# A change to a kernel

A Trainium2 kernel in raw Bass. Each change is traced through the code before it is run; then its result is given, and at the end why.

## The inputs

From the reference program:

~~~python
D_MODEL = 1024
BATCH = 1
SEQ = 256
DEPTH = 2
N_A_LAYERS = DEPTH // 2
N_B_LAYERS = DEPTH - N_A_LAYERS
LRU_WIDTH = D_MODEL
LRU_HEADS = 8
LRU_BLOCK = LRU_WIDTH // LRU_HEADS
CONV_WIDTH = 4
LRU_C = 8.0
ATTN_HEADS = 16
ATTN_HEAD_DIM = 64
ATTN_WIDTH = ATTN_HEADS * ATTN_HEAD_DIM
Q_BLOCK = 128
PEER_HEADS = 8
PEER_NKEYS = 128
PEER_EXPERTS = PEER_NKEYS * PEER_NKEYS
PEER_TOPK = 16
PEER_QDIM = 256
PEER_HALF = PEER_QDIM // 2
PEER_CHUNK = 128
PLE_DIM = 256
EPS = 1e-6
DEPTH_2 = 1
D_ATTN = D_MODEL // 2
HEAD_DIM_A = 64
N_HEADS_A = D_ATTN // HEAD_DIM_A
DILATED_PAIRS = ((128, 1), (512, 4), (2048, 16))
D_REC = D_MODEL - D_ATTN
HGRN_EXPAND = 128
N_HEADS_R = D_REC // HGRN_EXPAND
HEAD_DIM_R = D_REC // N_HEADS_R
HGRN_CHUNK = 32
D_FORGET = N_HEADS_R * HGRN_EXPAND
D_IN = 3 * D_ATTN + 2 * D_FORGET + 2 * D_REC
N_EXPERTS = 32
TOP_K = 4
D_FF = D_MODEL
SWIGLU_LIMIT = 7.0
SWIGLU_ALPHA = 1.702
MOE_BLOCK = 128
_drawn_inputs = setup_inputs
def setup_inputs(seed=0):
    out = dict(first_inputs(seed))
    for name, value in second_inputs(seed + 1).items():
        if name != "x":
            out[name + "_2"] = value
    return out
def setup_inputs(seed=0):
    import zlib
    import numpy as np
    out = dict(_drawn_inputs(seed))
    spreads = {}
    factors = {'a_b_r': 5.425,
     'a_b_i': 5.209,
     'norm_ffn': 2.799,
     'norm_ple': 4.641,
     'hgrn_lb_2': 3.028,
     'hgrn_norm_w_2': 2.674,
     'g_post_ffn_2': 3.97,
     'b_router_2': 2.669,
     'b_gu_2': 8.0,
     'b_down_2': 8.0}
    for name, (base, spread) in spreads.items():
        noise = np.random.default_rng([zlib.crc32(name.encode()), seed]).standard_normal(out[name].shape)
        drawn = base * np.exp(spread * noise) if base else spread * noise
        out[name] = __import__('jax').numpy.asarray(drawn.astype(out[name].dtype))
    for name, factor in factors.items():
        out[name] = (out[name] * factor).astype(out[name].dtype)
    return out
~~~

## The kernel

This version passes the check below. Parts that the changes do not touch are left out, as marked.

~~~python
from contextlib import ExitStack
import numpy as np
import concourse.bass as bass
from concourse import mybir
F32 = mybir.dt.float32
F32R = mybir.dt.float32r
U32 = mybir.dt.uint32
I32 = mybir.dt.int32
ALU = mybir.AluOpType
ACT = mybir.ActivationFunctionType
AX = mybir.AxisListType
P = 128
T = 256
TT = T // P
D = 1024
KC = D // P
EPS = 1e-6
HEADS = 16
PH = 8
NK = 128
TOPK = 16
E2 = 32
DIL_HEADS = 8
REC_HEADS = 4
CHUNK = 32
RING = 2
UNIT = 512
UNITS = 8
PARTS = 3
SLOT = 4096
NEG = -3.0e38
SC = 0.125
STREAM = (
# ... lines 34 to 40 left out
    ("moe", 6, ("D", "D", "D", "DAAA", "A", "A")),
)
BLOCK_TILES = 9
def stream_plan():
    first, ends, engine, nth, unit = {}, [], [], [], {}
    count = {"A": 0, "D": 0, "-": 0}
    for stage, slots, who in STREAM:
        first[stage] = len(ends)
        if stage.startswith(("peer_u", "peer_v")):
            unit[stage] = UNITS * 32 * len(unit)
        for s in range(slots):
            for e in (who[s] if isinstance(who, tuple) else who):
                count[e] += 1
                engine.append(e)
                nth.append(count[e])
            ends.append(len(engine))
    return first, ends, engine, nth, unit
VECS = ("norm_mix0", "norm_mix1", "kv_norm", "norm_ffn0", "norm_ffn1", "norm_ple0", "norm_ple1", "final_norm",
# ... lines 59 to 61 left out
V = {n: i for i, n in enumerate(VECS)}
C_MASK, C_TRI, C_ONES, C_NEG, C_CNT, C_REC, C_RESET = 0, 384, 512, 640, 1024, 1408, 1536
C_IOTA32, C_END = 1792, 1824
def constant_tables():
    k = np.arange(P)[:, None]
    q = np.arange(P)[None, :]
    one = np.ones((P, P), np.float32)
    strict = (k < q).astype(np.float32)
    mask = np.concatenate([strict, one, strict], 1)
    tri = (k > q).astype(np.float32)
    def count(q0, k0):
        d = (q0 + k) - (k0 + q)
        n = ((d >= 0) & (d <= 128)).astype(np.float32)
        n += ((d >= 0) & (d % 4 == 0) & (d <= 512))
        n += ((d >= 0) & (d % 16 == 0) & (d <= 2048))
        return n.astype(np.float32)
    cnt = np.concatenate([count(0, 0), count(128, 0), count(128, 128)], 1)
    neg = np.where(cnt > 0, 0.0, -1e30).astype(np.float32)
    rec = ((k // CHUNK == q // CHUNK) & (k <= q)).astype(np.float32)
    reset = np.tile((np.arange(T) % CHUNK != 0).astype(np.float32), (P, 1))
    iota = np.tile(np.arange(32, dtype=np.float32), (P, 1))
    small = np.concatenate([np.eye(P, dtype=np.float32), np.tile(np.arange(P, dtype=np.float32), (P, 1))], 1)
    late = np.concatenate([mask, tri, one, neg, cnt, rec, reset, iota], 1)
    assert late.shape[1] == C_END
    return small, late
def build(nc, d):
    FIRST, ENDS, TILE_ENGINE, TILE_NTH, FIRST_UNIT = stream_plan()
    SPLIT = {FIRST[k] + s: FIRST_UNIT[k] + UNITS * s for k in FIRST_UNIT for s in range(32)}
    def tile0(stage):
        s = FIRST[stage]
        return ENDS[s - 1] if s else 0
    with ExitStack() as ctx:
        def sb(name, shape, dt=F32):
            return ctx.enter_context(nc.sbuf_tensor(name, shape, dt))
        def sem(name):
            return ctx.enter_context(nc.semaphore(name))
        ring = sb("ring", [P, RING, SLOT])
        big = sb("big", [P, 32768])
        def region(at, *shape):
            n = int(np.prod(shape))
            v = big[:, at:at + n]
            if len(shape) == 2:
                return v.rearrange("p (a b) -> p a b", a=shape[0])
            if len(shape) == 3:
                return v.rearrange("p (a b c) -> p a b c", a=shape[0], b=shape[1])
            return v
# ... lines 108 to 115 left out
        ident = small[:, 0:P]
        iota = small[:, P:2 * P]
# ... lines 118 to 137 left out
        psum = ctx.enter_context(nc.psum_tensor("psum", [P, 8, 512], F32))
        def V8(name):
            return vecs[:, V[name], :]
        hs = region(0, TT, D)
# ... lines 142 to 165 left out
        late = region(12288, C_END)
# ... lines 167 to 200 left out
        bgu = region(4096, 2 * E2, 16)
        bdn = region(5120, D)
        wr = region(6144, KC, E2)
        br = region(6400, E2)
        rank = region(6464, TT, 66)
        G2 = region(6600, TT, 66)
        member = region(6740, TT, E2)
        G = region(6820, TT, E2)
        logit = region(6890, TT, E2)
        gT = region(6960, T)
        tk = region(7220, 64)
        tki = region(7290, 16).bitcast(U32)
        most = region(7310, E2)
        blocks = region(7350, 1).bitcast(I32)
        actT = region(8192, KC, P)
        xgT = region(9216, KC, P)
        S = region(10240, TT, P)
        SG = region(10496, TT, P)
        SGT = region(10752, T)
        Y = region(11008, D)
        xg = region(14336, 2, 2, P)
        sgm = region(14848, 2, 2, P)
        lin = region(15360, 2, 2, P)
        row2 = region(16384, D)
        acc = region(18432, TT, D)
        loaded = [sem(f"half_loaded{i}") for i in range(2 * RING)]
        half_done = sem("half_done")
# ... lines 228 to 232 left out
        tile_done = sem("tile_done")
        act_took = sem("act_took")
        dve_took = sem("dve_took")
# ... lines 236 to 260 left out
        moe_loaded, logits_done, gexp2_in, gexp2_out, g_ready, gT_done, gT_ready, bd_done, act_ready, sig_ready = [
            sem(f"moe_{n}") for n in ("loaded", "logits", "exp_in", "exp_out", "gates", "gates_turned", "gatesT",
                                      "bias_out", "act", "sigmoid")]
        blocks_ready, first_S, gather0_done, gather0_taken, S_ready, moe_done = [sem(f"moe_{n}") for n in (
            "blocks", "first_onehot", "gather0_done", "gather0_taken", "onehot", "done")]
        member_ready, ranks_done = sem("moe_member"), sem("moe_ranks")
# ... lines 267 to 269 left out
        def _(sp):
            sp.dma_start(h[:], d["x"][0].rearrange("(a p) d -> p a d", p=P)).then_inc(x_loaded, 16)
            def half(n, f, src, words=SLOT):
                at = f * words // 2
                sp.dma_start(ring[:, n % RING, at:at + words // 2], src[:, at:at + words // 2]).then_inc(
                    loaded[2 * (n % RING) + f], 16)
            def load(n, src, words=SLOT):
                b = n - RING
                for f in range(2):
                    if b in SPLIT:
                        sp.wait_ge(part_room, SPLIT[b] + UNITS // 2 * (f + 1) + PARTS - 1)
                    elif b >= 0 and f == 0:
                        sp.wait_ge(tile_done, ENDS[b])
                    half(n, f, src, words)
            def plain(stage, w):
                for s in range(w.shape[0]):
                    load(FIRST[stage] + s, w[s])
# ... lines 287 to 313 left out
            n0 = FIRST["moe"]
            w = d["moe"]
            for s in range(RING):
                load(n0 + s, w[0, s])
            sp.wait_ge(blocks_ready, 1)
            n = sp.value_load(blocks[0:1, 0:1], min_val=E2, max_val=2 * E2)
            def turn_of(s, i, src):
                sp.wait_ge(half_done, i * 6 + (s + 7))
                half(n0 + s, 0, src)
                sp.wait_ge(tile_done, i * BLOCK_TILES + ENDS[n0 + s])
                half(n0 + s, 1, src)
            with sp.Fori(0, n - 1) as i:
                for s in range(4):
                    turn_of(s, i, w[i % E2, s + 2])
                for s in range(4, 6):
                    turn_of(s, i, w[(i + 1) % E2, s - 4])
            for s in range(4):
                turn_of(s, n - 1, w[E2 - 1, s + 2])
# ... lines 332 to 335 left out
        def _(pe):
            def slot_in(n, extra=0, halves=(0, 1)):
                for f in halves:
                    pe.wait_ge(loaded[2 * (n % RING) + f], extra + 16 * (n // RING + 1))
                return ring[:, n % RING, :]
# ... lines 341 to 365 left out
            def turn(i, src=hs):
                pe.wait_ge(hs_ready, 2 * (i + 1))
                for b in range(4):
                    for k in range(2):
                        for t in range(TT):
                            c = (2 * b + k) * P
                            mm = pe.transpose(psum[:, 4 + b, k * T + t * P:k * T + (t + 1) * P],
                                              src[:, t, c:c + P], ident)
                    mm.then_inc(turned, 1)
# ... lines 375 to 381 left out
            pe.sem_inc(half_done, 6)
# ... lines 383 to 540 left out
            def spread(i):
                pe.wait_ge(diag_ready, i + 1)
                for k in range(KC):
                    mm = pe.matmul(psum[:, 4 + k // 4, (k % 4) * P:(k % 4 + 1) * P], late[:, C_ONES:C_ONES + P],
                                   diag[:, k, :], start=True, stop=True)
                mm.then_inc(row_done, 1)
# ... lines 547 to 643 left out
            pe.wait_ge(moe_loaded, 80)
# ... lines 645 to 656 left out
            pe.matmul(psum[:, 3, 2 * E2:3 * E2], ones, member[:, 0], start=True, stop=False)
            pe.matmul(psum[:, 3, 2 * E2:3 * E2], ones, member[:, 1], start=False, stop=True).then_inc(ranks_done, 1)
# ... lines 659 to 661 left out
            def gather(bank):
                for k in range(KC):
                    for t in range(TT):
                        mm = pe.matmul(psum[:, bank(k // 4), (k % 4) * P:(k % 4 + 1) * P], hs[:, t, k * P:(k + 1) * P],
                                       S[:, t, :], start=(t == 0), stop=(t == TT - 1))
                    if k % 4 == 3:
                        yield mm
            pe.wait_ge(first_S, 1)
            for mm in gather(lambda b: 5 + b):
                mm.then_inc(gather0_done, 1)
            pe.wait_ge(gather0_taken, 2)
# ... lines 673 to 676 left out
            def scatter(stop):
                for t in range(TT):
                    for c in range(2):
                        mm = pe.matmul(psum[:, 4 + 2 * t + c, :], SGT[:, t * P:(t + 1) * P], Y[:, c * 512:(c + 1) * 512],
                                       start=False, stop=stop, skip_group_check=True)
                return mm
            n0, m0 = FIRST["moe"], tile0("moe")
            n = pe.value_load(blocks[0:1, 0:1], min_val=E2, max_val=2 * E2)
            with pe.Fori(0, n) as i:
                def free(m):
                    j = m - m0
                    if j < 3:
                        pe.wait_ge(act_took, i * 5 + (TILE_NTH[m + 6] - 5))
                    elif TILE_ENGINE[m - 3] == "A":
                        pe.wait_ge(act_took, i * 5 + TILE_NTH[m - 3])
                    else:
                        pe.wait_ge(dve_took, i * 4 + TILE_NTH[m - 3])
                for s in range(4):
                    free(m0 + s)
                    for f in range(4):
                        if f % 2 == 0:
                            w = slot_in(n0 + s, i * 48, (f // 2,)).rearrange("p (g k f) -> p g k f", g=4, k=KC)
                        for k in range(KC):
                            mm = pe.matmul(psum[:, (m0 + s) % 3, f * P:(f + 1) * P], w[:, f, k, :],
                                           xgT[:, k, :], start=(k == 0), stop=(k == KC - 1))
                        if f == 1:
                            mm.then_inc(half_done, 1)
                    mm.then_inc(tile_done, 1)
                    if s == 0:
                        pe.wait_ge(act_took, i * 5 + (TILE_NTH[m0 + 8] - 5))
                        scatter(False)
                pe.wait_ge(S_ready, i + 1)
                free(m0 + 4)
                for t in range(TT):
                    mm = pe.transpose(psum[:, (m0 + 4) % 3, t * P:(t + 1) * P], SG[:, t, :], ident)
                mm.then_inc(tile_done, 1)
                free(m0 + 5)
                free(m0 + 6)
                for mm in gather(lambda b: (m0 + 5 + b) % 3):
                    mm.then_inc(tile_done, 1)
                pe.wait_ge(act_ready, i * 4 + 4)
                for s in range(4, 6):
                    m = m0 + 3 + s
                    free(m)
                    for k in range(KC):
                        if k % 4 == 0:
                            w = slot_in(n0 + s, i * 48, (k // 4,)).rearrange("p (k f) -> p k f", k=KC)
                        mm = pe.matmul(psum[:, m % 3, :], actT[:, k, :], w[:, k, :], start=(k == 0), stop=(k == KC - 1))
                        if k == 3:
                            mm.then_inc(half_done, 1)
                    mm.then_inc(tile_done, 1)
            pe.wait_ge(act_took, n * 5 + (TILE_NTH[m0 + 8] - 5))
# ... lines 729 to 731 left out
        def _(act):
            act.dma_start(small[:], d["small"]).then_inc(small_loaded, 16)
            act.dma_start(vecs[:], d["vecs"]).then_inc(small_loaded, 16)
            def tile_in(m, plus=0):
                act.wait_ge(tile_done, plus + (m + 1))
                return psum[:, m % 3, :]
            def root(i):
                act.wait_ge(var_ready, i + 1)
                act.activation(std[:], ms[:], ACT.Sqrt).then_inc(std_ready, 1)
            def two(x):
                return x.rearrange("p (a b) -> p a b", a=2)
# ... lines 743 to 916 left out
            for b in range(2):
                act.wait_ge(gather0_done, b + 1)
                act.activation(xgT[:, 4 * b:4 * b + 4, :], psum[:, 5 + b, :].rearrange("p (a b) -> p a b", a=4),
                               ACT.Copy).then_inc(gather0_taken, 1)
            m = tile0("moe")
            act.wait_ge(blocks_ready, 1)
            n = act.value_load(blocks[0:1, 0:1], min_val=E2, max_val=2 * E2)
            with act.Fori(0, n) as i:
                for s in range(4):
                    act.wait_ge(dve_took, i * 4 + TILE_NTH[m + s])
                    act.activation(sgm[:, s % 2], xg[:, s % 2], ACT.Sigmoid, scale=1.702).then_inc(sig_ready, 1)
                act.activation(SGT, tile_in(m + 4, i * BLOCK_TILES)[:, 0:T], ACT.Copy).then_inc(act_took, 1)
                for b in range(2):
                    act.activation(xgT[:, 4 * b:4 * b + 4, :],
                                   tile_in(m + 5 + b, i * BLOCK_TILES).rearrange("p (a b) -> p a b", a=4),
                                   ACT.Copy).then_inc(act_took, 1)
                for c in range(2):
                    act.activation(Y[:, c * 512:(c + 1) * 512], tile_in(m + 7 + c, i * BLOCK_TILES),
                                   ACT.Copy).then_inc(act_took, 1)
            root(10)
        @block.vector
        def _(dve):
            def tile_in(m, plus=0):
                dve.wait_ge(tile_done, plus + (m + 1))
                return psum[:, m % 3, :]
            def two(x):
                return x.rearrange("p (a b) -> p a b", a=2)
            def wide(v, n):
                return v.unsqueeze(2).to_broadcast([P, v.shape[1], n])
# ... lines 946 to 1248 left out
            def spread(i, vec, row=row):
                for k in range(KC):
                    j = dve.tensor_scalar(diag[:, k, :], ident, vec[:, k:k + 1], None, ALU.mult)
                j.then_inc(diag_ready, 1)
                dve.wait_ge(row_done, i + 1)
                dve.tensor_copy(row.rearrange("p (a b) -> p a b", a=2), psum[:, 4:6, :])
                dve.drain()
# ... lines 1256 to 1389 left out
            m = tile0("mix_out")
# ... lines 1391 to 1441 left out
            dve.drain()
# ... lines 1443 to 1455 left out
            dve.memset(rank[:, :, 2 * E2:66], -1.0)
            dve.memset(G2[:, :, 2 * E2:66], 0.0)
            for t in range(TT):
                dve.scalar_tensor_tensor(rank[:, t, 0:E2], ranks[:, t, :], 1.0, member[:, t, :], ALU.add, ALU.mult)
                dve.tensor_copy(G2[:, t, 0:E2], G[:, t, :])
                dve.tensor_copy(G2[:, t, E2:2 * E2], G[:, t, :])
            dve.tensor_reduce(most[:, 0:1], psum[:, 3, 2 * E2:3 * E2], AX.X, ALU.max)
            dve.drain()
            for t in range(TT):
                dve.tensor_scalar(rank[:, t, 0:E2], rank[:, t, 0:E2], -1.0, None, ALU.add)
            dve.tensor_scalar(most[:, 1:2], most[:, 0:1], P + 0.5, float(E2), ALU.is_gt, ALU.mult)
            dve.drain()
            for t in range(TT):
                dve.tensor_scalar(rank[:, t, E2:2 * E2], rank[:, t, 0:E2], -float(P), None, ALU.add)
            dve.tensor_scalar(most[:, 2:3], most[:, 1:2], float(E2), None, ALU.add)
            dve.drain()
            dve.tensor_copy(blocks, most[:, 2:3])
            for t in range(TT):
                dve.tensor_scalar(S[:, t, :], iota, rank[:, t, 0:1], None, ALU.is_equal)
            dve.wait_ge(gT_done, 1)
            dve.tensor_copy(gT[0:E2, :], psum[0:E2, 4, 0:T])
            dve.drain().then_inc(first_S, 1)
            dve.drain().then_inc(blocks_ready, 1)
            m = tile0("moe")
            rflat, gflat = (v.rearrange("p a b -> p (a b)") for v in (rank, G2))
            bflat = bgu.rearrange("p a b -> p (a b)")
            n = dve.value_load(blocks[0:1, 0:1], min_val=E2, max_val=2 * E2)
            with dve.Fori(0, n) as i:
                for s in range(4):
                    x = tile_in(m + s, i * BLOCK_TILES)
                    for f in range(2):
                        dve.tensor_scalar(xg[:, s % 2, f, :], x[:, f * P:(f + 1) * P],
                                          bflat[:, bass.ds(i * 16 + (2 * s + f), 1)], 7.0, ALU.add, ALU.min)
                    for f in range(2):
                        j = dve.tensor_scalar(lin[:, s % 2, f, :], x[:, (2 + f) * P:(3 + f) * P],
                                              bflat[:, bass.ds(i * 16 + (8 + 2 * s + f), 1)], 7.0, ALU.add, ALU.min)
                    j.then_inc(dve_took, 1)
                    dve.drain()
                    if s == 0:
                        for t in range(TT):
                            dve.tensor_scalar(S[:, t, :], iota, rflat[:, bass.ds(i + (t * 66 + 1), 1)], None, ALU.is_equal)
                            dve.tensor_scalar(SG[:, t, :], iota, rflat[:, bass.ds(i + t * 66, 1)],
                                              gflat[:, bass.ds(i + t * 66, 1)], ALU.is_equal, ALU.mult)
                        dve.drain().then_inc(S_ready, 1)
                    dve.tensor_scalar(lin[:, s % 2], lin[:, s % 2], -7.0, 1.0, ALU.max, ALU.add)
                    dve.drain()
                    dve.tensor_tensor(lin[:, s % 2], lin[:, s % 2], xg[:, s % 2], ALU.mult)
                    dve.drain()
                    dve.wait_ge(sig_ready, i * 4 + (s + 1))
                    dve.tensor_tensor(actT[:, 2 * s:2 * s + 2, :], lin[:, s % 2], sgm[:, s % 2], ALU.mult).then_inc(act_ready, 1)
# ... lines 1506 to 1513 left out
        def _(pool):
# ... lines 1515 to 1520 left out
            def lows(stage, start, end):
                n0, u0 = FIRST[stage], FIRST_UNIT[stage]
                rounds = (end - start) // 48
                with pool.Fori(0, rounds) as it:
                    for j in range(start, start + 48):
                        low(u0 + j, n0 + j // UNITS, j % UNITS, it)
                for j in range(start + 48 * rounds, end):
                    low(u0 + j, n0 + j // UNITS, j % UNITS)
# ... lines 1529 to 1532 left out
                def distances(b, at):
                    pool.tensor_tensor(away[:, b], iota.unsqueeze(1).to_broadcast([P, 4, P]),
                                       scratch[:, bass.ds(at, 4)].unsqueeze(2).to_broadcast([P, 4, P]),
                                       ALU.subtract).then_inc(away_ready, 1)
# ... lines 1537 to 1544 left out
            for i in range(2):
                pool.dma_start(bgu[:, i * E2:(i + 1) * E2], d["bgu"]).then_inc(moe_loaded, 16)
# ... lines 1547 to 1549 left out
def _columns(w, width=512):
    k, n = w.shape
    return np.ascontiguousarray(
        w.reshape(k // P, P, n // width, width).transpose(2, 1, 0, 3)).reshape(n // width, P, k // P * width)
def _vec(v):
    return v.reshape(-1, 8, P).transpose(2, 0, 1)
def kernel(**inputs):
# ... lines 1557 to 1587 left out
    moe = np.empty((E2, 6, P, SLOT), np.float32)
    moe[:, 0:4] = a["w_gu_2"][0].reshape(E2, KC, P, 2, 4, 2, P).transpose(0, 4, 2, 3, 5, 1, 6).reshape(E2, 4, P, SLOT)
    moe[:, 4:6] = a["w_down_2"][0].reshape(E2, KC, P, 2, 512).transpose(0, 3, 2, 1, 4).reshape(E2, 2, P, SLOT)
    out["moe"] = moe
    out["bgu"] = np.ascontiguousarray(a["b_gu_2"][0].reshape(E2, 16, P).transpose(2, 0, 1))
# ... lines 1593 to 1596 left out
    d = {k: nc.dram_tensor(f"in_{k}", v.shape, F32, kind="ExternalInput").ap() for k, v in out.items()}
    d["out"] = nc.dram_tensor("out_0", (1, T, D), F32, kind="ExternalOutput").ap()
# ... lines 1599 to 1602 left out
~~~

## The check

Each version is built for the chip and then run in the instruction-level simulator with its race detector on. The run must end, and the outputs must be finite and agree with the reference within bounds. A version can fail by a data race, a semaphore race, a deadlock, NaN or inf, wrong values, a read of memory that it has not written, or a refusal by the build. The simulator fills memory that was never written with NaN and refuses most reads of bytes that still belong to an earlier tile. The race detector takes semaphore waits and drains, with what follows from them, as order. Queue order serves between TensorE's matmuls and transposes, except in the row-tile case below; on another engine it does not order a compute instruction's write after an earlier compute instruction's read, whatever the distance. It also counts as data races, when nothing orders them, two engines on one PSUM bank and 32-partition quadrant, reads included; two matmuls from different row tiles of one tiling mode into one bank and quadrant; and two Pool instructions in which different Q7 cores both read or both write the same 16 partitions, the cores being counted from each operand's start partition. A wait on an engine's compute instruction covers its earlier compute instructions. Most reads of SBUF or PSUM bytes last written under another tensor's name are refused, padding included.

## Change 1, to the kernel above

~~~diff
--- before.py
+++ after.py
@@ -38,9 +38,10 @@
     ("peer_q1", 4, "AA"), ("peer_keys1", 1, "A" * 8), ("peer_u1", 32, "AA"), ("peer_v1", 32, "--"),
     ("ple_gate1", 2, "AA"), ("ple_proj1", 1, "DDDD"),
     ("ada", 12, "D"), ("mix_in", 7, ("AA", "AA", "AA", "DD", "AA", "AA", "DD")), ("mix_out", 2, "DD"),
-    ("moe", 6, ("D", "D", "D", "DAAA", "A", "A")),
 )
-BLOCK_TILES = 9
+CAP = 64
+BLOCKS = E2 + T * 4 // CAP
+HALVES = 12
 def stream_plan():
     first, ends, engine, nth, unit = {}, [], [], [], {}
     count = {"A": 0, "D": 0, "-": 0}
@@ -61,7 +62,7 @@
         "ada0", "ada1", "ada2", "ada3", "ada4", "ada5")
 V = {n: i for i, n in enumerate(VECS)}
 C_MASK, C_TRI, C_ONES, C_NEG, C_CNT, C_REC, C_RESET = 0, 384, 512, 640, 1024, 1408, 1536
-C_IOTA32, C_END = 1792, 1824
+C_IOTA32, C_ECOL, C_END = 1792, 1824, 1832
 def constant_tables():
     k = np.arange(P)[:, None]
     q = np.arange(P)[None, :]
@@ -81,7 +82,8 @@
     reset = np.tile((np.arange(T) % CHUNK != 0).astype(np.float32), (P, 1))
     iota = np.tile(np.arange(32, dtype=np.float32), (P, 1))
     small = np.concatenate([np.eye(P, dtype=np.float32), np.tile(np.arange(P, dtype=np.float32), (P, 1))], 1)
-    late = np.concatenate([mask, tri, one, neg, cnt, rec, reset, iota], 1)
+    ecol = np.tile(np.arange(P, dtype=np.float32)[:, None], (1, 8))
+    late = np.concatenate([mask, tri, one, neg, cnt, rec, reset, iota, ecol], 1)
     assert late.shape[1] == C_END
     return small, late
 def build(nc, d):
@@ -198,33 +200,43 @@
         blast = region(31744, 4, 8)
         decay = region(31776, 4, 8)
         ysb = region(18432, TT, D)
-        bgu = region(4096, 2 * E2, 16)
-        bdn = region(5120, D)
-        wr = region(6144, KC, E2)
-        br = region(6400, E2)
-        rank = region(6464, TT, 66)
-        G2 = region(6600, TT, 66)
-        member = region(6740, TT, E2)
-        G = region(6820, TT, E2)
-        logit = region(6890, TT, E2)
-        gT = region(6960, T)
-        tk = region(7220, 64)
-        tki = region(7290, 16).bitcast(U32)
-        most = region(7310, E2)
-        blocks = region(7350, 1).bitcast(I32)
-        actT = region(8192, KC, P)
-        xgT = region(9216, KC, P)
-        S = region(10240, TT, P)
-        SG = region(10496, TT, P)
-        SGT = region(10752, T)
-        Y = region(11008, D)
-        xg = region(14336, 2, 2, P)
-        sgm = region(14848, 2, 2, P)
-        lin = region(15360, 2, 2, P)
+        wring = [ring[:, r // 2, (r % 2) * 2048:(r % 2 + 1) * 2048] for r in range(4)] + [
+            region(at, 2048) for at in (22528, 24576, 26624, 28672, 30720, 4096, 6144, 8192)]
+        bdn = region(10240, D)
+        wr = region(11264, KC, E2)
+        br = region(11520, E2)
+        rank = region(11552, TT, E2)
+        member = region(11616, TT, E2)
+        G = region(11680, TT, E2)
+        logit = region(11744, TT, E2)
+        tk = region(11808, 64)
+        tki = region(11872, 16).bitcast(U32)
+        nb = region(11888, BLOCKS)
+        nth = region(11936, BLOCKS)
+        rs = region(11984, BLOCKS)
+        sel = region(12032, BLOCKS)
+        rankB = region(12080, TT, BLOCKS)
+        blocks = region(12176, 1).bitcast(I32)
+        cell = region(12177, 1).bitcast(I32)
+        experts_of = region(12184, 64).bitcast(I32)
+        S = region(14144, TT, CAP)
+        E = region(14272, CAP)
+        bgu = region(14336, 2 * D)
         row2 = region(16384, D)
-        acc = region(18432, TT, D)
+        Y = region(16384, 512)
+        SGT = region(16896, T)
+        SG = region(17152, TT, 2, CAP)
+        xgT = region(17408, KC, CAP)
+        actT = region(17920, 4, P)
+        g1 = region(18432, 512)
+        sig = region(18944, 512)
+        lin = region(19456, 512)
+        act_sb = region(19968, 512)
+        rankT = region(20480, T)
+        gT = region(20736, T)
+        GB = region(20992, TT, BLOCKS)
+        acc = region(22528, TT, D)
         loaded = [sem(f"half_loaded{i}") for i in range(2 * RING)]
-        half_done = sem("half_done")
         hi_ready = sem("hi_ready")
         lo_ready, pool_lo_ready = sem("lo_ready"), sem("pool_lo_ready")
         part_room = sem("part_room")
@@ -261,8 +273,15 @@
         moe_loaded, logits_done, gexp2_in, gexp2_out, g_ready, gT_done, gT_ready, bd_done, act_ready, sig_ready = [
             sem(f"moe_{n}") for n in ("loaded", "logits", "exp_in", "exp_out", "gates", "gates_turned", "gatesT",
                                       "bias_out", "act", "sigmoid")]
-        blocks_ready, first_S, gather0_done, gather0_taken, S_ready, moe_done = [sem(f"moe_{n}") for n in (
-            "blocks", "first_onehot", "gather0_done", "gather0_taken", "onehot", "done")]
+        w_loaded = [sem(f"moe_w{i}") for i in range(HALVES)]
+        w_free, cell_ready, cell_seen, cell_taken, first_ready = [sem(f"moe_{n}") for n in (
+            "w_free", "expert_ready", "expert_seen", "expert_taken", "first_onehot")]
+        nb_ready, start_done, sel_ready, table_done, bgu_zero = [sem(f"moe_{n}") for n in (
+            "nblocks", "starts", "selection", "table", "bias_zero")]
+        gate_up_done, gate_taken, gather_done, x_taken, S_ready, SG_ready, E_ready = [sem(f"moe_{n}") for n in (
+            "gate_up", "gate_taken", "gather_done", "x_taken", "onehot", "gates_onehot", "bias_onehot")]
+        turn_done, actT_taken, actT_taken2, sgt_done, sgt_taken, out_taken, moe_done = [sem(f"moe_{n}") for n in (
+            "act_turned", "act_taken", "act_taken2", "sg_turned", "sg_taken", "out_taken", "done")]
         member_ready, ranks_done = sem("moe_member"), sem("moe_ranks")
         y_ready, out_stored = sem("y_ready"), sem("out_stored")
         block = ctx.enter_context(nc.Block())
@@ -311,24 +330,24 @@
             plain("ada", d["ada"])
             plain("mix_in", d["mix_in"])
             plain("mix_out", d["mix_out"])
-            n0 = FIRST["moe"]
             w = d["moe"]
-            for s in range(RING):
-                load(n0 + s, w[0, s])
-            sp.wait_ge(blocks_ready, 1)
-            n = sp.value_load(blocks[0:1, 0:1], min_val=E2, max_val=2 * E2)
-            def turn_of(s, i, src):
-                sp.wait_ge(half_done, i * 6 + (s + 7))
-                half(n0 + s, 0, src)
-                sp.wait_ge(tile_done, i * BLOCK_TILES + ENDS[n0 + s])
-                half(n0 + s, 1, src)
+            sp.wait_ge(tile_done, ENDS[FIRST["mix_out"]])
+            for r in range(2):
+                sp.dma_start(wring[r], w[0, r]).then_inc(w_loaded[r], 16)
+            sp.wait_ge(tile_done, ENDS[FIRST["mix_out"] + 1])
+            for r in range(2, HALVES):
+                sp.dma_start(wring[r], w[0, r]).then_inc(w_loaded[r], 16)
+            sp.wait_ge(cell_ready, 1)
+            n = sp.value_load(blocks[0:1, 0:1], min_val=E2, max_val=BLOCKS - 1)
             with sp.Fori(0, n - 1) as i:
-                for s in range(4):
-                    turn_of(s, i, w[i % E2, s + 2])
-                for s in range(4, 6):
-                    turn_of(s, i, w[(i + 1) % E2, s - 4])
-            for s in range(4):
-                turn_of(s, n - 1, w[E2 - 1, s + 2])
+                sp.wait_ge(cell_ready, i + 1)
+                sp.sem_inc(cell_seen, 1)
+                e = sp.value_load(cell[0:1, 0:1], min_val=0, max_val=E2 - 1)
+                sp.drain().then_inc(cell_taken, 1)
+                for r in range(HALVES):
+                    sp.wait_ge(w_free, i * HALVES + (r + 1))
+                    sp.dma_start(wring[r], w[e, r]).then_inc(w_loaded[r], 16)
+            sp.sem_inc(cell_taken, 2)
             sp.wait_ge(y_ready, TT)
             sp.dma_start(d["out"][0].rearrange("(a p) d -> p a d", p=P), hs).then_inc(out_stored, 16)
             sp.wait_ge(out_stored, 16)
@@ -379,7 +398,6 @@
                     pe.wait_ge(lo_ready, (0 if it is None else it * 32) + (j + 1 - (j + 1) // 3))
                 return whi[:, j % PARTS, :], wlo[:, j % PARTS, :]
             pe.sem_inc(part_room, 2)
-            pe.sem_inc(half_done, 6)
             pe.wait_ge(small_loaded, 32)
             turn(0)
             pe.wait_ge(xT_ready, 4)
@@ -641,7 +659,7 @@
             spread(2)
             spread(3)
             pe.wait_ge(xT_ready, 40)
-            pe.wait_ge(moe_loaded, 80)
+            pe.wait_ge(moe_loaded, 64)
             for t in range(TT):
                 for k in range(KC):
                     pe.matmul(psum[:, 3, t * E2:(t + 1) * E2], xT[:, k, t * P:(t + 1) * P], wr[:, k, :],
@@ -654,78 +672,89 @@
             pe.matmul(psum[:, 3, 0:E2], strict, member[:, 0], start=True, stop=True)
             pe.matmul(psum[:, 3, E2:2 * E2], ones, member[:, 0], start=True, stop=False)
             pe.matmul(psum[:, 3, E2:2 * E2], strict, member[:, 1], start=False, stop=True)
-            pe.matmul(psum[:, 3, 2 * E2:3 * E2], ones, member[:, 0], start=True, stop=False)
-            pe.matmul(psum[:, 3, 2 * E2:3 * E2], ones, member[:, 1], start=False, stop=True).then_inc(ranks_done, 1)
+            for t in range(TT):
+                mm = pe.matmul(psum[0:E2, 5, 0:BLOCKS], member[:, t], ones[:, 0:BLOCKS], start=(t == 0), stop=(t == 1))
+            mm.then_inc(ranks_done, 1)
             for t in range(TT):
                 mm = pe.transpose(psum[0:E2, 4, t * P:(t + 1) * P], G[:, t, :], ident)
             mm.then_inc(gT_done, 1)
-            def gather(bank):
+            pe.wait_ge(nb_ready, 1)
+            for t in range(TT):
+                pe.transpose(psum[0:E2, 6, t * P:(t + 1) * P], rank[:, t, :], ident)
+            pe.matmul(psum[0:E2, 5, 64:64 + BLOCKS], strict[0:E2, 0:E2], nb[0:E2, :], start=True, stop=True)
+            pe.matmul(psum[0:1, 5, 128:129], ones[0:E2, 0:1], nb[0:E2, 0:1], start=True, stop=True).then_inc(start_done, 1)
+            pe.wait_ge(sel_ready, 1)
+            for t in range(TT):
+                o = psum[:, 7, t * BLOCKS:(t + 1) * BLOCKS]
+                pe.matmul(o, rankT[0:E2, t * P:(t + 1) * P], sel[0:E2, :], start=True, stop=False)
+                pe.matmul(o, ones[0:E2, :], rs[0:E2, :], start=False, stop=True)
+                pe.matmul(psum[:, 7, (2 + t) * BLOCKS:(3 + t) * BLOCKS], gT[0:E2, t * P:(t + 1) * P], sel[0:E2, :],
+                          start=True, stop=True)
+            pe.matmul(psum[0:1, 7, 4 * BLOCKS:5 * BLOCKS], late[0:E2, C_ECOL:C_ECOL + 1], sel[0:E2, :],
+                      start=True, stop=True).then_inc(table_done, 1)
+            def gather():
                 for k in range(KC):
                     for t in range(TT):
-                        mm = pe.matmul(psum[:, bank(k // 4), (k % 4) * P:(k % 4 + 1) * P], hs[:, t, k * P:(k + 1) * P],
+                        mm = pe.matmul(psum[:, 2, k * CAP:(k + 1) * CAP], hs[:, t, k * P:(k + 1) * P],
                                        S[:, t, :], start=(t == 0), stop=(t == TT - 1))
-                    if k % 4 == 3:
-                        yield mm
-            pe.wait_ge(first_S, 1)
-            for mm in gather(lambda b: 5 + b):
-                mm.then_inc(gather0_done, 1)
-            pe.wait_ge(gather0_taken, 2)
+                mm.then_inc(gather_done, 1)
+            def scatter(stop):
+                for t in range(TT):
+                    for c in range(2):
+                        r = slice(CAP * c, CAP * (c + 1))
+                        mm = pe.matmul(psum[:, 4 + 2 * t + c, :], SGT[r, t * P:(t + 1) * P], Y[r, :],
+                                       start=False, stop=stop, skip_group_check=True)
+                return mm
+            pe.wait_ge(first_ready, 1)
+            gather()
             for t in range(TT):
                 for c in range(2):
                     pe.matmul(psum[:, 4 + 2 * t + c, :], gT[0:E2, t * P:(t + 1) * P],
                               bdn[0:E2, c * 512:(c + 1) * 512], start=True, stop=False, skip_group_check=True)
-            def scatter(stop):
+            n = pe.value_load(blocks[0:1, 0:1], min_val=E2, max_val=BLOCKS - 1)
+            with pe.Fori(0, n) as i:
+                pe.wait_ge(E_ready, i + 1)
+                pe.wait_ge(x_taken, i + 1)
+                pe.wait_ge(sgt_taken, i + 1)
+                for b in range(2):
+                    for c in range(2):
+                        pe.matmul(psum[CAP * c:CAP * (c + 1), b, :], E, bgu[:, (2 * b + c) * 512:(2 * b + c + 1) * 512],
+                                  start=True, stop=False, skip_group_check=True)
+                for k in range(KC):
+                    pe.wait_ge(w_loaded[k], i * 16 + 16)
+                    for b in range(2):
+                        for c in range(2):
+                            mm = pe.matmul(psum[CAP * c:CAP * (c + 1), b, :], xgT[:, k, :],
+                                           wring[k][:, (2 * b + c) * 512:(2 * b + c + 1) * 512],
+                                           start=False, stop=(k == KC - 1), skip_group_check=True)
+                        if b == 0 and k == KC - 1:
+                            mm.then_inc(gate_up_done, 1)
+                    mm.then_inc(w_free, 1)
+                pe.wait_ge(out_taken, i + 1)
+                scatter(False)
+                pe.wait_ge(S_ready, i + 1)
+                gather()
+                pe.wait_ge(act_ready, i + 1)
+                for c in range(4):
+                    mm = pe.transpose(psum[:, 3, c * P:(c + 1) * P], act_sb[:, c * P:(c + 1) * P], ident)
+                    if c % 2:
+                        mm.then_inc(turn_done, 1)
+                pe.wait_ge(SG_ready, i + 1)
                 for t in range(TT):
-                    for c in range(2):
-                        mm = pe.matmul(psum[:, 4 + 2 * t + c, :], SGT[:, t * P:(t + 1) * P], Y[:, c * 512:(c + 1) * 512],
-                                       start=False, stop=stop, skip_group_check=True)
-                return mm
-            n0, m0 = FIRST["moe"], tile0("moe")
-            n = pe.value_load(blocks[0:1, 0:1], min_val=E2, max_val=2 * E2)
-            with pe.Fori(0, n) as i:
-                def free(m):
-                    j = m - m0
-                    if j < 3:
-                        pe.wait_ge(act_took, i * 5 + (TILE_NTH[m + 6] - 5))
-                    elif TILE_ENGINE[m - 3] == "A":
-                        pe.wait_ge(act_took, i * 5 + TILE_NTH[m - 3])
-                    else:
-                        pe.wait_ge(dve_took, i * 4 + TILE_NTH[m - 3])
-                for s in range(4):
-                    free(m0 + s)
-                    for f in range(4):
-                        if f % 2 == 0:
-                            w = slot_in(n0 + s, i * 48, (f // 2,)).rearrange("p (g k f) -> p g k f", g=4, k=KC)
-                        for k in range(KC):
-                            mm = pe.matmul(psum[:, (m0 + s) % 3, f * P:(f + 1) * P], w[:, f, k, :],
-                                           xgT[:, k, :], start=(k == 0), stop=(k == KC - 1))
-                        if f == 1:
-                            mm.then_inc(half_done, 1)
-                    mm.then_inc(tile_done, 1)
-                    if s == 0:
-                        pe.wait_ge(act_took, i * 5 + (TILE_NTH[m0 + 8] - 5))
-                        scatter(False)
-                pe.wait_ge(S_ready, i + 1)
-                free(m0 + 4)
-                for t in range(TT):
-                    mm = pe.transpose(psum[:, (m0 + 4) % 3, t * P:(t + 1) * P], SG[:, t, :], ident)
-                mm.then_inc(tile_done, 1)
-                free(m0 + 5)
-                free(m0 + 6)
-                for mm in gather(lambda b: (m0 + 5 + b) % 3):
-                    mm.then_inc(tile_done, 1)
-                pe.wait_ge(act_ready, i * 4 + 4)
-                for s in range(4, 6):
-                    m = m0 + 3 + s
-                    free(m)
-                    for k in range(KC):
-                        if k % 4 == 0:
-                            w = slot_in(n0 + s, i * 48, (k // 4,)).rearrange("p (k f) -> p k f", k=KC)
-                        mm = pe.matmul(psum[:, m % 3, :], actT[:, k, :], w[:, k, :], start=(k == 0), stop=(k == KC - 1))
-                        if k == 3:
-                            mm.then_inc(half_done, 1)
-                    mm.then_inc(tile_done, 1)
-            pe.wait_ge(act_took, n * 5 + (TILE_NTH[m0 + 8] - 5))
+                    mm = pe.transpose(psum[:, 1, t * P:(t + 1) * P], SG[:, t].rearrange("p a b -> p (a b)"), ident)
+                mm.then_inc(sgt_done, 1)
+                pe.wait_ge(x_taken, i + 2)
+                for j in range(4):
+                    pe.wait_ge(w_loaded[8 + j], i * 16 + 16)
+                    if j % 2 == 0:
+                        pe.wait_ge(actT_taken2 if j else actT_taken, i + 1)
+                    for f in range(2):
+                        for c in range(2):
+                            mm = pe.matmul(psum[CAP * c:CAP * (c + 1), 2, :], actT[:, j, f * CAP:(f + 1) * CAP],
+                                           wring[8 + j][:, (2 * f + c) * 512:(2 * f + c + 1) * 512],
+                                           start=(j + f == 0), stop=(j + f == 4), skip_group_check=True)
+                    mm.then_inc(w_free, 1)
+            pe.wait_ge(out_taken, n + 1)
             scatter(True).then_inc(moe_done, 1)
             spread(4)
         @block.scalar
@@ -914,25 +943,24 @@
             root(9)
             act.wait_ge(gexp2_in, 1)
             act.activation(tk[:, 16:32], tk[:, 16:32], ACT.Exp).then_inc(gexp2_out, 1)
-            for b in range(2):
-                act.wait_ge(gather0_done, b + 1)
-                act.activation(xgT[:, 4 * b:4 * b + 4, :], psum[:, 5 + b, :].rearrange("p (a b) -> p a b", a=4),
-                               ACT.Copy).then_inc(gather0_taken, 1)
-            m = tile0("moe")
-            act.wait_ge(blocks_ready, 1)
-            n = act.value_load(blocks[0:1, 0:1], min_val=E2, max_val=2 * E2)
+            act.sem_inc(out_taken, 1)
+            act.sem_inc(sgt_taken, 1)
+            act.wait_ge(gather_done, 1)
+            act.activation(xgT, psum[:, 2, :].rearrange("p (a b) -> p a b", a=KC), ACT.Copy).then_inc(x_taken, 1)
+            act.wait_ge(cell_ready, 1)
+            n = act.value_load(blocks[0:1, 0:1], min_val=E2, max_val=BLOCKS - 1)
             with act.Fori(0, n) as i:
-                for s in range(4):
-                    act.wait_ge(dve_took, i * 4 + TILE_NTH[m + s])
-                    act.activation(sgm[:, s % 2], xg[:, s % 2], ACT.Sigmoid, scale=1.702).then_inc(sig_ready, 1)
-                act.activation(SGT, tile_in(m + 4, i * BLOCK_TILES)[:, 0:T], ACT.Copy).then_inc(act_took, 1)
-                for b in range(2):
-                    act.activation(xgT[:, 4 * b:4 * b + 4, :],
-                                   tile_in(m + 5 + b, i * BLOCK_TILES).rearrange("p (a b) -> p a b", a=4),
-                                   ACT.Copy).then_inc(act_took, 1)
-                for c in range(2):
-                    act.activation(Y[:, c * 512:(c + 1) * 512], tile_in(m + 7 + c, i * BLOCK_TILES),
-                                   ACT.Copy).then_inc(act_took, 1)
+                act.wait_ge(gate_taken, i + 1)
+                act.activation(sig, g1, ACT.Sigmoid, scale=1.702).then_inc(sig_ready, 1)
+                act.wait_ge(gather_done, i + 2)
+                act.activation(xgT, psum[:, 2, :].rearrange("p (a b) -> p a b", a=KC), ACT.Copy).then_inc(x_taken, 1)
+                act.wait_ge(turn_done, i * 2 + 1)
+                act.activation(actT[:, 0:2, :], psum[:, 3, 0:256].rearrange("p (a b) -> p a b", a=2),
+                               ACT.Copy).then_inc(actT_taken, 1)
+                act.wait_ge(sgt_done, i + 1)
+                act.activation(SGT, psum[:, 1, 0:T], ACT.Copy).then_inc(sgt_taken, 1)
+                act.wait_ge(w_free, i * HALVES + HALVES)
+                act.activation(Y, psum[:, 2, :], ACT.Copy).then_inc(out_taken, 1)
             root(10)
         @block.vector
         def _(dve):
@@ -1439,6 +1467,8 @@
             dve.memset(member, 0.0)
             dve.memset(Y, 0.0)
             dve.memset(SGT, 0.0)
+            dve.memset(sel, 0.0)
+            dve.memset(region(12184, 64), 0.0)
             dve.drain()
             i32 = late[:, C_IOTA32:C_IOTA32 + E2]
             for k in range(4):
@@ -1453,56 +1483,68 @@
             dve.drain().then_inc(member_ready, 1)
             dve.wait_ge(ranks_done, 1)
             ranks = psum[:, 3, 0:2 * E2].rearrange("p (a b) -> p a b", a=2)
-            dve.memset(rank[:, :, 2 * E2:66], -1.0)
-            dve.memset(G2[:, :, 2 * E2:66], 0.0)
-            for t in range(TT):
-                dve.scalar_tensor_tensor(rank[:, t, 0:E2], ranks[:, t, :], 1.0, member[:, t, :], ALU.add, ALU.mult)
-                dve.tensor_copy(G2[:, t, 0:E2], G[:, t, :])
-                dve.tensor_copy(G2[:, t, E2:2 * E2], G[:, t, :])
-            dve.tensor_reduce(most[:, 0:1], psum[:, 3, 2 * E2:3 * E2], AX.X, ALU.max)
-            dve.drain()
-            for t in range(TT):
-                dve.tensor_scalar(rank[:, t, 0:E2], rank[:, t, 0:E2], -1.0, None, ALU.add)
-            dve.tensor_scalar(most[:, 1:2], most[:, 0:1], P + 0.5, float(E2), ALU.is_gt, ALU.mult)
-            dve.drain()
-            for t in range(TT):
-                dve.tensor_scalar(rank[:, t, E2:2 * E2], rank[:, t, 0:E2], -float(P), None, ALU.add)
-            dve.tensor_scalar(most[:, 2:3], most[:, 1:2], float(E2), None, ALU.add)
-            dve.drain()
-            dve.tensor_copy(blocks, most[:, 2:3])
-            for t in range(TT):
-                dve.tensor_scalar(S[:, t, :], iota, rank[:, t, 0:1], None, ALU.is_equal)
+            counts = psum[0:E2, 5, 0:BLOCKS]
+            for t in range(TT):
+                dve.scalar_tensor_tensor(rank[:, t, :], ranks[:, t, :], 1000.0, member[:, t, :], ALU.add, ALU.mult)
+            dve.tensor_scalar(nb[0:E2, :], counts, CAP + 0.5, 1.0, ALU.is_gt, ALU.add)
+            dve.drain()
+            for t in range(TT):
+                dve.tensor_scalar(rank[:, t, :], rank[:, t, :], -1000.0, None, ALU.add)
+            for k in range(2, T // CAP):
+                dve.scalar_tensor_tensor(nb[0:E2, :], counts, CAP * k + 0.5, nb[0:E2, :], ALU.is_gt, ALU.add)
+                dve.drain()
+            dve.drain().then_inc(nb_ready, 1)
             dve.wait_ge(gT_done, 1)
             dve.tensor_copy(gT[0:E2, :], psum[0:E2, 4, 0:T])
-            dve.drain().then_inc(first_S, 1)
-            dve.drain().then_inc(blocks_ready, 1)
-            m = tile0("moe")
-            rflat, gflat = (v.rearrange("p a b -> p (a b)") for v in (rank, G2))
-            bflat = bgu.rearrange("p a b -> p (a b)")
-            n = dve.value_load(blocks[0:1, 0:1], min_val=E2, max_val=2 * E2)
+            dve.wait_ge(start_done, 1)
+            dve.tensor_tensor(nth[0:E2, :], iota[0:E2, 0:BLOCKS], psum[0:E2, 5, 64:64 + BLOCKS], ALU.subtract)
+            dve.tensor_copy(rankT[0:E2, :], psum[0:E2, 6, 0:T])
+            dve.tensor_copy(blocks[0:1, :], psum[0:1, 5, 128:129])
+            dve.drain()
+            dve.tensor_tensor(rs[0:E2, :], nth[0:E2, :], nb[0:E2, :], ALU.is_lt)
+            dve.drain()
+            dve.scalar_tensor_tensor(sel[0:E2, :], nth[0:E2, :], -0.5, rs[0:E2, :], ALU.is_gt, ALU.mult)
+            dve.drain()
+            dve.scalar_tensor_tensor(rs[0:E2, :], sel[0:E2, :], -float(CAP), nth[0:E2, :], ALU.mult, ALU.mult)
+            dve.drain().then_inc(sel_ready, 1)
+            dve.tensor_copy(E, sel[:, 0:1].to_broadcast([P, CAP])).then_inc(E_ready, 1)
+            dve.wait_ge(table_done, 1)
+            dve.tensor_copy(rankB, psum[:, 7, 0:2 * BLOCKS].rearrange("p (a b) -> p a b", a=2))
+            dve.tensor_copy(GB, psum[:, 7, 2 * BLOCKS:4 * BLOCKS].rearrange("p (a b) -> p a b", a=2))
+            dve.tensor_copy(experts_of[0:1, 0:BLOCKS], psum[0:1, 7, 4 * BLOCKS:5 * BLOCKS])
+            dve.drain()
+            dve.tensor_copy(cell[0:1, :], experts_of[0:1, 1:2])
+            for t in range(TT):
+                dve.tensor_scalar(S[:, t, :], iota[:, 0:CAP], rankB[:, t, 0:1], None, ALU.is_equal)
+            dve.drain().then_inc(first_ready, 1)
+            dve.drain().then_inc(cell_ready, 1)
+            rflat, gflat = (v.rearrange("p a b -> p (a b)") for v in (rankB, GB))
+            n = dve.value_load(blocks[0:1, 0:1], min_val=E2, max_val=BLOCKS - 1)
             with dve.Fori(0, n) as i:
-                for s in range(4):
-                    x = tile_in(m + s, i * BLOCK_TILES)
-                    for f in range(2):
-                        dve.tensor_scalar(xg[:, s % 2, f, :], x[:, f * P:(f + 1) * P],
-                                          bflat[:, bass.ds(i * 16 + (2 * s + f), 1)], 7.0, ALU.add, ALU.min)
-                    for f in range(2):
-                        j = dve.tensor_scalar(lin[:, s % 2, f, :], x[:, (2 + f) * P:(3 + f) * P],
-                                              bflat[:, bass.ds(i * 16 + (8 + 2 * s + f), 1)], 7.0, ALU.add, ALU.min)
-                    j.then_inc(dve_took, 1)
-                    dve.drain()
-                    if s == 0:
-                        for t in range(TT):
-                            dve.tensor_scalar(S[:, t, :], iota, rflat[:, bass.ds(i + (t * 66 + 1), 1)], None, ALU.is_equal)
-                            dve.tensor_scalar(SG[:, t, :], iota, rflat[:, bass.ds(i + t * 66, 1)],
-                                              gflat[:, bass.ds(i + t * 66, 1)], ALU.is_equal, ALU.mult)
-                        dve.drain().then_inc(S_ready, 1)
-                    dve.tensor_scalar(lin[:, s % 2], lin[:, s % 2], -7.0, 1.0, ALU.max, ALU.add)
-                    dve.drain()
-                    dve.tensor_tensor(lin[:, s % 2], lin[:, s % 2], xg[:, s % 2], ALU.mult)
-                    dve.drain()
-                    dve.wait_ge(sig_ready, i * 4 + (s + 1))
-                    dve.tensor_tensor(actT[:, 2 * s:2 * s + 2, :], lin[:, s % 2], sgm[:, s % 2], ALU.mult).then_inc(act_ready, 1)
+                dve.wait_ge(gather_done, i + 1)
+                for t in range(TT):
+                    j = dve.tensor_scalar(S[:, t, :], iota[:, 0:CAP], rflat[:, bass.ds(i + (t * BLOCKS + 1), 1)], None,
+                                          ALU.is_equal)
+                j.then_inc(S_ready, 1)
+                for t in range(TT):
+                    j = dve.tensor_scalar(SG[:, t], iota[:, 0:CAP].unsqueeze(1).to_broadcast([P, 2, CAP]),
+                                          rflat[:, bass.ds(i + t * BLOCKS, 1)], gflat[:, bass.ds(i + t * BLOCKS, 1)],
+                                          ALU.is_equal, ALU.mult)
+                j.then_inc(SG_ready, 1)
+                dve.wait_ge(gate_up_done, i + 1)
+                dve.tensor_scalar(g1, psum[:, 0, :], 7.0, None, ALU.min).then_inc(gate_taken, 1)
+                dve.wait_ge(w_free, i * HALVES + KC)
+                dve.tensor_scalar(lin, psum[:, 1, :], 7.0, -7.0, ALU.min, ALU.max)
+                dve.drain()
+                dve.scalar_tensor_tensor(lin, lin, 1.0, g1, ALU.add, ALU.mult)
+                dve.drain()
+                dve.wait_ge(sig_ready, i + 1)
+                dve.tensor_tensor(act_sb, lin, sig, ALU.mult).then_inc(act_ready, 1)
+                dve.tensor_copy(E, sel[:, bass.ds(i + 1, 1)].to_broadcast([P, CAP])).then_inc(E_ready, 1)
+                dve.wait_ge(turn_done, i * 2 + 2)
+                dve.tensor_copy(actT[:, 2:4, :], psum[:, 3, 256:512].rearrange("p (a b) -> p a b", a=2)).then_inc(actT_taken2, 1)
+                dve.wait_ge(cell_taken, i + 1)
+                dve.tensor_copy(cell[0:1, :], experts_of[0:1, bass.ds(i + 2, 1)]).then_inc(cell_ready, 1)
             dve.wait_ge(moe_done, 1)
             for t in range(TT):
                 dve.tensor_copy(acc[:, t, :].rearrange("p (a b) -> p a b", a=2), psum[:, 4 + 2 * t:6 + 2 * t, :])
@@ -1542,8 +1584,9 @@
                         distances(b, it * 8 + (4 * b + 8))
                 lows(f"peer_v{l}", PARTS - 1, 256)
             pool.wait_ge(hs_ready, 18)
-            for i in range(2):
-                pool.dma_start(bgu[:, i * E2:(i + 1) * E2], d["bgu"]).then_inc(moe_loaded, 16)
+            pool.memset(bgu, 0.0).then_inc(bgu_zero, 1)
+            pool.wait_ge(bgu_zero, 1)
+            pool.dma_start(bgu[0:E2, :], d["bgu"]).then_inc(moe_loaded, 16)
             pool.dma_start(bdn[0:E2, :], d["bdn"]).then_inc(moe_loaded, 16)
             pool.dma_start(wr, d["wr"]).then_inc(moe_loaded, 16)
             pool.dma_start(br[0:1, :], d["br"]).then_inc(moe_loaded, 16)
@@ -1585,11 +1628,11 @@
     out["ada"] = _columns(a["w_ada_2"][0])
     out["mix_in"] = _columns(a["w_in_2"][0])
     out["mix_out"] = _columns(a["w_out_2"][0])
-    moe = np.empty((E2, 6, P, SLOT), np.float32)
-    moe[:, 0:4] = a["w_gu_2"][0].reshape(E2, KC, P, 2, 4, 2, P).transpose(0, 4, 2, 3, 5, 1, 6).reshape(E2, 4, P, SLOT)
-    moe[:, 4:6] = a["w_down_2"][0].reshape(E2, KC, P, 2, 512).transpose(0, 3, 2, 1, 4).reshape(E2, 2, P, SLOT)
+    moe = np.empty((E2, HALVES, P, 2048), np.float32)
+    moe[:, 0:8] = a["w_gu_2"][0].reshape(E2, KC, P, 2048)
+    moe[:, 8:12] = a["w_down_2"][0].reshape(E2, 2, 4, P, D).transpose(0, 2, 3, 1, 4).reshape(E2, 4, P, 2048)
     out["moe"] = moe
-    out["bgu"] = np.ascontiguousarray(a["b_gu_2"][0].reshape(E2, 16, P).transpose(2, 0, 1))
+    out["bgu"] = a["b_gu_2"][0]
     out["bdn"] = a["b_down_2"][0]
     out["wr"] = np.ascontiguousarray(a["w_router_2"][0].reshape(KC, P, E2).transpose(1, 0, 2))
     out["br"] = a["b_router_2"]
~~~

### Trace

1. The diff, in order.
- STREAM loses "moe"; CAP = 64, BLOCKS = 32 + 1024/64 = 48, HALVES = 12.
- `late` gains `ecol`: C_END is 1832, so it ends at 14120.
- Regions: twelve `wring` halves (four in `ring`, eight in `big`); routing tables at 10240 to 12248; S, E and bgu at 14144 to 16384; Y, SGT, SG, xgT, actT, g1, sig, lin, act_sb, rankT, gT and GB at 16384 to 21088; acc at 22528.
- Semaphores: `w_loaded[12]`, `w_free`, the cell set, and a set for each hand-over.
- SP: whole halves, with the expert read from `cell`.
- PE: counts, starts and tables in banks 3 to 7; loop with banks 0 and 1 gate/up, 2 gather/down, 3 act transposes, 1 SG transposes, 4 to 7 output.
- ACT, DVE and Pool follow; `moe` and `bgu` are laid out again on the host.

2. Regions. `late` ends at 14120, S starts at 14144, E ends at 14336 and bgu at 16384. The `big` halves run 22528 to 32768 and 4096 to 10240, inside 32768. Y shares 16384 with row2. The homes of `diag`, `row` and `xT`, and the parity of FIRST["mix_out"], are in lines left out; no judgement is drawn from them.

3. Can n exceed its bound? `nb` is 1 plus one each for count > 64.5, 128.5 and 192.5. Over 1024 assignments the extra blocks stay below 16, so n lies in 32..47 and max_val = 47 fits. The last trip is i = 46: `rflat` index i + 48 + 1 = 95 of 96, `sel` column 47 of 48, `experts_of` index 48 of 64, with all 64 zeroed first. In range.

4. Are the tables right? `rank` is (r + 1000)·member − 1000, exact for members. `sel` is (nth > −0.5)·(nth < nb), and `rs` is −64·nth·sel. Bank 7 sums rankT·sel + ones·rs = rank − 64·nth. Columns past n give 0, which only shapes an unused final gather. The chain drains between dependent steps, and the bank 5 starts are written only after `nb_ready`, when counts have been read. Values hold.

5. Operands and layout. Gate columns are the first 1024 and linear the second; `(2 * b + c) * 512` puts them in bank b, partitions 64c. Transposed chunk j with half f is hidden index 512f + 128j + p, matching the down layout (j, P, f, D). E is zero from partition 32 on because `sel` was zeroed, and bgu is zeroed by Pool before the DMA. Stop occurs at j + f = 4, i.e. j = 3, f = 1.

6. Could row tiles collide in one bank? `scatter` with K = 64 uses rows 0 for c = 0 (banks 4, 6) and rows 64 for c = 1 (banks 5, 7): each bank has one row tile of that mode. The bias `gT` matmuls use K = 32 at row 0, another mode. In banks 0 to 2 the halves differ by column tile, and the Trainium skill's PSUM page says a `first_mm` clears bits only in the quadrants written, so the starts leave each other alone.

7. Does the weight ring hold? PE increments `w_free` in order r = 0..11. SP at trip 0 waits r + 1, at trip 5 waits 60 + r + 1, then refills half r; PE waits `i * 16 + 16` on that half's own semaphore. SP's n − 1 refills plus the first load give n uses. For `cell`, SP gives n − 1 + 2 = n + 1 and DVE asks at most n. No hang.

8. PSUM hand-overs across trips. Bank 0 and 1 for trip 1 wait `E_ready` 2, which DVE raises after reading both, and `sgt_taken` 2, after ACT has read bank 1. Bank 2: down waits `x_taken` i + 2; the next gather follows `out_taken` i + 1, which is 2 at trip 1 and covers the Y copy. Bank 3: act transposes at trip 1 follow `act_ready` 2, raised after DVE copied its half; ACT's half precedes its `out_taken`. Ordered.

9. SBUF buffers rewritten each trip, in turn.
- S: DVE waits `gather_done` i + 1 before writing; the reader is that gather.
- E: written after `w_free` i·12 + 8, past the bias matmuls.
- g1, sig, lin: `sig_ready`, `gate_taken`, the `w_free` waits and DVE's drains order them.
- act_sb: the previous `turn_done` 2i was waited on.
- actT: both writers have passed a `w_free` that includes the previous down matmuls.
- xgT, SGT, Y: ACT waits for the PE reader through `gather_done`, `sgt_done` and `w_free`.
What holds SG?

10. SG by hand. PE at trip 0 issues: `gather()` (gather_done becomes 2), four act transposes (turn_done becomes 2), `pe.wait_ge(SG_ready, i + 1)`, then `pe.transpose(psum[:, 1, ...], SG[:, t]...)` with `sgt_done` to 1. DVE at trip 0 wrote SG before the act transposes, so its `SG_ready` = 1 is already up. DVE then waits `turn_done` 2, copies actT[:, 2:4], waits `cell_taken` 1 and copies cell. At trip 1 it waits `gather_done` 2, writes S twice, and writes `SG[:, t]`. The waits seen are gather_done 2 and turn_done 2, both raised before the SG transposes in PE order. Neither covers them.

11. Does another chain close it? `cell_taken` 1 comes from SP trip 0, before any `w_free` wait. At trip i, DVE has waited `cell_taken` i, raised in SP trip i − 1 after SP passed `w_free` 12(i − 1), which ends PE trip i − 2; the transposes in question belong to PE trip i − 1. `sig_ready` i comes from ACT before its `sgt_done` wait. The `w_free` that would cover them, i·12 + 8, stands in DVE trip i after the SG write. `sgt_done` is waited on only by ACT, and its result `sgt_taken` only by PE. At trip 20 the same: gather_done 21 and turn_done 40 precede the transposes of trip 19. So nothing orders the DVE write of SG after the PE read of the former SG. On a timeline the transposes may well finish first, but no semaphore says so, and a drain on DVE says nothing of PE.

12. Weighing. Tables, layouts, counts and PSUM turns trace through. The SG rewrite against the earlier transposes is unordered from trip 1 on, on every schedule, since n is at least 32; no printed line gives a refusal or a hang ahead of it. The buffers whose places are left out remain a secondary doubt, also of the race kind. The expected failure is a data race on SG between VectorE's write and TensorE's read.

Verdict before the run: it fails with a data race (chance of passing: 6 in 100).

### Result

The version failed with a data race.

~~~text
PsumBankConflict: PSUM bank conflict (core 0): Activation READ(psum) and the earlier PE WRITE(psum) both use PSUM bank 3, partitions 0-31, and nothing orders them: the earlier instruction is PE instruction #11400 and engine Activation is only synchronized with PE instructions through #11398.
Prior Instruction I-6176 :  PE Matmult out=[dt.float32@psum_set+1920:[[4096, 128], [1, 128]]] in=[dt.float32@small_set:[[256, 128], [1, 128]], dt.float32@big_set+20352:[[32768, 128], [1, 128]]] start_tensor_calc=True stop_tensor_calc=True is_transpose=True tile_size=(128, 128) tile_position=(0, 0)  update:S[moe_act_turned]++1
Current Instruction I-8420 : ACT Activation wait:S[moe_act_turned]>=R[Activation_tmp_8417] out=[dt.float32@big_set+17920:[[32768, 128], [1, 256]]] in=[dt.float32@psum_set+1536:[[4096, 128], [1, 256]], 0, 1, 0] func=ActivationFunctionType.Copy  update:S[moe_act_taken]++1
~~~

## Trying a fix

PE writes all four `act_sb` transposes into bank 3 and raises `turn_done` after `c` = 1 and `c` = 3. ACT waits for `i * 2 + 1`, so it is synchronized through #11398, while #11400 is two transposes later. Its output +1920 is 3 * 512 + 384 and its input +20352 is 19968 + 384: `c` = 3. ACT reads +1536, the same bank. Different columns do not separate two engines. The change's shared bank set this off; step 8 missed it. Waiting for 2 in ACT alone would leave ACT and DVE reading bank 3 together, so each half needs its own bank. Bank 0 is free: `act_ready` follows DVE's read of it, and `actT_taken` precedes the next trip. The SG race of steps 9 to 11 also needs a DVE wait on `sgt_done`.

~~~diff
--- before.py
+++ after.py
@@ -737,5 +737,5 @@
                 pe.wait_ge(act_ready, i + 1)
                 for c in range(4):
-                    mm = pe.transpose(psum[:, 3, c * P:(c + 1) * P], act_sb[:, c * P:(c + 1) * P], ident)
+                    mm = pe.transpose(psum[:, 3 * (c // 2), c * P:(c + 1) * P], act_sb[:, c * P:(c + 1) * P], ident)
                     if c % 2:
                         mm.then_inc(turn_done, 1)
@@ -956,5 +956,5 @@
                 act.activation(xgT, psum[:, 2, :].rearrange("p (a b) -> p a b", a=KC), ACT.Copy).then_inc(x_taken, 1)
                 act.wait_ge(turn_done, i * 2 + 1)
-                act.activation(actT[:, 0:2, :], psum[:, 3, 0:256].rearrange("p (a b) -> p a b", a=2),
+                act.activation(actT[:, 0:2, :], psum[:, 0, 0:256].rearrange("p (a b) -> p a b", a=2),
                                ACT.Copy).then_inc(actT_taken, 1)
                 act.wait_ge(sgt_done, i + 1)
@@ -1544,4 +1544,5 @@
                 dve.wait_ge(turn_done, i * 2 + 2)
                 dve.tensor_copy(actT[:, 2:4, :], psum[:, 3, 256:512].rearrange("p (a b) -> p a b", a=2)).then_inc(actT_taken2, 1)
+                dve.wait_ge(sgt_done, i + 1)
                 dve.wait_ge(cell_taken, i + 1)
                 dve.tensor_copy(cell[0:1, :], experts_of[0:1, bass.ds(i + 2, 1)]).then_inc(cell_ready, 1)
~~~

ACT now reads bank 0 while PE writes banks 3, 1 and 2, and DVE alone reads bank 3. The new `sgt_done` wait closes a DVE trip, before the next SG write. PE reaches those transposes with only `SG_ready` and `act_ready` from that DVE trip, both already raised, so no cycle forms. No space is added. The remaining risk is a later hand-over, or values in the end part, that this early stop hid. Chance of passing: 82 in 100.

The patched version passed the check.

The run confirms the bank split and the `sgt_done` wait together, neither tested alone and not on a chip. The patch cures both; the next `cell` copy now waits for the SG transposes. Corrections: "each half needs its own bank" overlooks ordering PE, ACT and DVE in bank 3; "only" omits `S_ready`; bank 2's down matmuls follow `actT_taken`, so PE does not write that bank during ACT's bank 0 read.

## Why change 1 failed

The rule that decides the case is the check's: two engines may not be unordered on one PSUM bank and 32-partition quadrant, reads included, so disjoint columns are no protection.

Before the change each loop tile had a bank of the three-bank rotation to itself. `tile_done` rose after its last matmul, one engine took it, and `free` held back the next writer. `half_done` split a tile only for SP's weight loads.

The second fault falls under the ordinary data-race rule: a rewrite of SG needs a wait that covers PE's last read of it. `gather_done` and `turn_done` are raised before that read.

A chip would be harmed when the bank accesses overlap: the Trainium skill's PSUM page reports `PSUM_COLLISION` and wrong reads for TensorE-write against ScalarE-read, even at disjoint columns.

The trace in hindsight. The outcome was forecast from a cause other than the reported one: the conflict is in bank 3, not on SG. Steps 10 and 11 decided the forecast.

Step 8 is false where it closes bank 3 with "Ordered." It checked the turn from one trip to the next, which holds, but not the hand-over within a trip. Step 12 repeats this with "PSUM turns trace through".

The SG fault of step 10 holds by the check's rules. The message does not show it, and it was not run alone. The patched version lacks it: `dve.wait_ge(sgt_done, i + 1)` at the end of a trip orders the next rewrite behind the transposes. The doubt of step 2 about left-out placements is settled for the simulator, as the patched version leaves the regions alone and passes.

To carry over. When one PSUM bank is filled in parts and signalled part by part, check whether the producer's later parts, or a reader on another engine, can touch the same 32-partition quadrant of that bank with nothing ordering them against the first reader; disjoint columns do not count as order.
